# A change to a kernel

A Trainium2 kernel in Tile. Each change is traced through the code before it is run; then its result is given, and at the end why.

## The inputs

From the reference program:

~~~python
D_MODEL = 1024
BATCH = 1
SEQ = 512
DEPTH = 1
MIX_WIDTH = 512
FOX_HEAD_DIM = 64
FOX_HEADS = MIX_WIDTH // FOX_HEAD_DIM
FOX_BLOCK = 128
HGRN_KEY_DIM = 64
HGRN_HEADS = MIX_WIDTH // HGRN_KEY_DIM
HGRN_VAL_DIM = MIX_WIDTH // HGRN_HEADS
HGRN_CHUNK = 64
RWKV_HEAD_DIM = 64
RWKV_HEADS = MIX_WIDTH // RWKV_HEAD_DIM
RWKV_DECAY_RANK = 64
RWKV_ICLR_RANK = 64
RWKV_VRES_RANK = 32
RWKV_GATE_RANK = 128
RWKV_LN_EPS = 64e-5
N_BRANCH = 3
D_FF = 2816
CONV_WIDTH = 3
NORM_EPS = 1e-6
MASK_VALUE = -1e30
LOG_FLOOR = 1e-30
FOX_SIZES = (MIX_WIDTH, MIX_WIDTH, MIX_WIDTH, FOX_HEADS)
HGRN_SIZES = (MIX_WIDTH, MIX_WIDTH, MIX_WIDTH, MIX_WIDTH)
RWKV_SIZES = (MIX_WIDTH, MIX_WIDTH, MIX_WIDTH, RWKV_DECAY_RANK, RWKV_ICLR_RANK, RWKV_GATE_RANK)
GATE_SIZES = (D_MODEL, D_MODEL, D_MODEL)
GROUP_SIZES = (sum(FOX_SIZES), sum(HGRN_SIZES), sum(RWKV_SIZES), sum(GATE_SIZES))
N_IN = sum(GROUP_SIZES)
kernel_name = 'hybrid_fox_hgrn2_rwkv7_block'
_first_inputs = setup_inputs
~~~

The reference program's inputs, by name, type and shape:

~~~text
x: float32 [1, 512, 1024]
c: float32 [1, 1024]
w_ada: float32 [1, 1024, 6144]
b_ada: float32 [1, 6144]
norm1_g: float32 [1, 1024]
norm2_g: float32 [1, 1024]
w_in: float32 [1, 1024, 8456]
fox_b_f: float32 [1, 8]
fox_q_gain: float32 [1, 64]
fox_k_gain: float32 [1, 64]
hgrn_lb: float32 [1, 512]
hgrn_o_gain: float32 [1, 64]
rwkv_mu: float32 [1, 1792]
rwkv_w0: float32 [1, 512]
rwkv_w2: float32 [1, 64, 512]
rwkv_a0: float32 [1, 512]
rwkv_a2: float32 [1, 64, 512]
rwkv_g2: float32 [1, 128, 512]
rwkv_k_k: float32 [1, 512]
rwkv_k_a: float32 [1, 512]
rwkv_r_k: float32 [1, 8, 64]
rwkv_ln_w: float32 [1, 512]
rwkv_ln_b: float32 [1, 512]
rwkv_vres_down: float32 [0, 1024, 32]
rwkv_vres_mu: float32 [0, 32]
rwkv_v0: float32 [0, 512]
rwkv_v2: float32 [0, 32, 512]
w_branch: float32 [1, 3, 512, 1024]
w_out: float32 [1, 1024, 1024]
w_up: float32 [1, 1024, 5632]
conv_w: float32 [1, 3, 5632]
conv_b: float32 [1, 5632]
w_down: float32 [1, 2816, 1024]
~~~

## The kernel

This version passes the check below. Parts that the changes do not touch are left out, as marked.

~~~python
import math
from contextlib import ExitStack
import concourse.bass as bass
import concourse.tile as tile
from concourse import mybir
from concourse._compat import with_exitstack
F32 = mybir.dt.float32
F32R = mybir.dt.float32r
I32 = mybir.dt.int32
AF = mybir.ActivationFunctionType
ALU = mybir.AluOpType
AX = mybir.AxisListType
PSUM = bass.MemoryType.PSUM
DRAM = bass.MemoryType.DRAM
D, S, W, DFF = 1024, 512, 512, 2816
FOX0, HG0, RW0, GA0 = 0, 1544, 3592, 5384
EXPM = math.exp(-0.5)
CONST_COLS = [("ident", 128), ("sel", 128), ("gmask0", 128), ("gmask1", 128), ("tri", 128), ("bones", 128),
              ("hind", 2), ("half16", 2), ("half32", 2), ("id64", 64), ("sel8", 8), ("i16", 256), ("causal", 512)]
CONST_OFF, _o = {}, 0
for _n, _w in CONST_COLS:
    CONST_OFF[_n] = (_o, _o + _w)
    _o += _w
NCONST = _o
EARLY = 256
LEVELS = (1, 2, 4, 8, 16, 32)
ROWS = [("b_ada", 48), ("norm1_g", 8), ("norm2_g", 8), ("rwkv_mu", 14), ("rwkv_w0", 4), ("rwkv_a0", 4),
        ("rwkv_k_k", 4), ("rwkv_k_a", 4), ("rwkv_r_k", 4), ("rwkv_ln_w", 4), ("rwkv_ln_b", 4),
        ("hgrn_lb", 4), ("c", 8), ("fox_q_gain", 1), ("fox_k_gain", 1), ("hgrn_o_gain", 1), ("fox_b_f", 1)]
ROW_OFF, _o = {}, 0
for _n, _w in ROWS:
    ROW_OFF[_n] = _o
    _o += _w
NROWS = _o
@with_exitstack
def block_kernel(ctx: ExitStack, tc: tile.TileContext, I, out, dbg=None, upto=99):
    nc = tc.nc
    sync, v, s, g, pe = nc.sync, nc.vector, nc.scalar, nc.gpsimd, nc.tensor
    P = 128
    cp = ctx.enter_context(tc.tile_pool(name="c", bufs=1))
    hp = ctx.enter_context(tc.tile_pool(name="h", bufs=1))
    wp = ctx.enter_context(tc.tile_pool(name="w", bufs=3))
    bp = ctx.enter_context(tc.tile_pool(name="b", bufs=1))
    dp = ctx.enter_context(tc.tile_pool(name="d", bufs=1, space=DRAM))
    psm = ctx.enter_context(tc.tile_pool(name="psm", bufs=3, space=PSUM))
    psb = ctx.enter_context(tc.tile_pool(name="psb", bufs=5, space=PSUM))
    NP2 = 62
    WB = (3, 6, 6)
    LO_POOL = 3
    ADAB = 4
    LAT = (0.5, 2.5)
    MORDER = (1, 0, 2)
    cnt = [0]
    def nm(n):
        cnt[0] += 1
        return f"{n}_{cnt[0]}"
    def T2(n, shape=(P, 512), dt=F32):
        return bp.tile(list(shape), dt, tag="p2", bufs=NP2, name=nm(n))
    def small(n, shape, bufs=2):
        return bp.tile(list(shape), F32, tag="sm_" + n, bufs=bufs, name=nm(n))
    clk = [0.0]
    def mm(o, lhsT, rhs, start=True, stop=True):
        n = rhs.free_size() if hasattr(rhs, "free_size") else math.prod(rhs.shape[1:])
        if rhs.dtype == F32R:
            clk[0] += n / 2400
        else:
            half = (0.5 if lhsT.shape[0] <= 64 else 1.0) * (0.25 if math.prod(lhsT.shape[1:]) <= 32 else 1.0)
            clk[0] += half * max(0.17, n / 600)
        pe.matmul(o, lhsT=lhsT, rhs=rhs, start=start, stop=stop)
    def transpose(o, i, idn):
        clk[0] += 0.11 if i.shape[0] > 64 else 0.07
        pe.transpose(o, i, idn)
    avail = {}
    def need(*keys):
        for k in keys:
            while k not in avail:
                yield None
        t = max(avail[k][0] for k in keys) - clk[0]
        if t > 0:
            yield t
        return [avail[k][1] for k in keys]
    def post(key, val, lat=0.0):
        avail[key] = (clk[0] + lat, val)
    def run(streams):
        live = [[gen, 0.0, False] for gen in streams]
        while live:
            done = False
            for st in live:
                if st[1] > clk[0] + 1e-9:
                    continue
                c0, n0 = clk[0], len(avail)
                try:
                    lat = next(st[0])
                except StopIteration:
                    live.remove(st)
                    done = True
                    break
                if lat is None and c0 == clk[0] and n0 == len(avail):
                    continue
                lat = lat or 0.0
                st[1] = clk[0] + (lat * LAT[0] + LAT[1] if lat else 0.0)
                done = True
                break
            if not done:
                later = [st[1] for st in live if st[1] > clk[0] + 1e-9]
                assert later, "streams wait for each other"
                clk[0] = min(later)
    def PSM():
        return psm.tile([P, 512], F32, tag="mm", name=nm("mm"))
    def PSB():
        return psb.tile([P, 512], F32, tag="br", name=nm("br"))
    def dump(name, ap_sb, ap_dram):
        if dbg is not None and name in dbg:
            sync.dma_start(ap_dram(dbg[name]), ap_sb)
    def bc(ap, axis, shape):
        return ap.unsqueeze(axis).broadcast_to(list(shape))
    def as3(t, b):
        return t.rearrange("p (a b) -> p a b", b=b)
    con = cp.tile([P, NCONST], F32, name="con")
    lmask = cp.tile([P, 6, 64], I32, name="lmask")
    sync.dma_start(con[:, 0:EARLY], I["consts"][:, 0:EARLY])
    def K(n):
        a, b = CONST_OFF[n]
        return con[:, a:b]
    ident = K("ident")
    rows = cp.tile([P, 128], F32, name="rows")
    g.memset(rows, 0.0)
    for n, w in ROWS:
        o = ROW_OFF[n]
        src = I[n]
        q = sync if n in ("c", "b_ada", "norm1_g") else s
        if n == "fox_b_f":
            q.dma_start(rows[o:o + 1, 0:8], src)
        elif w == 1:
            for hh in range(2):
                q.dma_start(rows[o:o + 1, hh * 64:hh * 64 + 64], src)
        else:
            src = src.rearrange("l (a b) -> (l a) b", b=128) if n != "rwkv_r_k" else src.rearrange(
                "l (a e) d -> (l a) (e d)", e=2)
            q.dma_start(rows[o:o + w, :], src)
    ps0 = PSB()
    pe.transpose(ps0[:, :128], rows, ident)
    cols = cp.tile([P, 128], F32, name="cols")
    v.tensor_copy(cols, ps0[:, :128])
    def C(n, j=0, k=1):
        o = ROW_OFF[n] + j
        return cols[:, o:o + k]
    neghalf = cp.tile([P, 64], F32, name="neghalf")
    g.memset(neghalf, -0.5)
    xt = [[T2("x") for _ in range(2)] for _ in range(4)]
    sig_c = small("sigc", [P, 8])
    s.activation(sig_c, C("c", 0, 8), AF.Sigmoid)
    cs = small("cs", [P, 8])
    v.tensor_tensor(out=cs, in0=sig_c, in1=C("c", 0, 8), op=ALU.mult)
    cb = cp.tile([P, 8, 32], F32, name="cb")
    v.tensor_copy(cb, bc(cs, 2, [P, 8, 32]))
    modc = cp.tile([P, 48], F32, name="modc")
    def ada_load(j):
        raws = []
        for k in range(8):
            raw = wp.tile([P, 512], F32, tag="ada", bufs=ADAB, name=nm("ada"))
            sync.dma_start(raw, I["w_ada"][0, k * P:(k + 1) * P, j * 512:(j + 1) * 512])
            raws.append(raw)
        return raws
    def ada_mm(raws, ps):
        for k in range(8):
            q = k % 4
            mm(ps[32 * q:32 * q + 32, :], cb[:, k, :], raws[k], k < 4, k >= 4)
            yield 0.0
    def ada_cols(j, part):
        ps = PSB()
        for q in range(4):
            mm(ps[:, q:q + 1], part[:, q * P:(q + 1) * P], K("sel")[:, 0:1])
        v.tensor_tensor(out=modc[:, 4 * j:4 * j + 4], in0=ps[:, 0:4], in1=C("b_ada", 4 * j, 4), op=ALU.add)
    def ada_first(j):
        ps = PSB()
        for _ in ada_mm(ada_load(j), ps):
            pass
        part = T2("adap")
        v.tensor_copy(part, ps)
        ada_cols(j, part)
    ada_first(2)
    ada_first(0)
    for tt in range(4):
        for hf in range(2):
            sync.dma_start(xt[tt][hf], I["x"][0, tt * P:(tt + 1) * P, hf * 512:(hf + 1) * 512])
    ada_first(3)
    ada_first(1)
    sync.dma_start(con[:, EARLY:], I["consts"][:, EARLY:])
    sync.dma_start(lmask, I["masks"].rearrange("p (a b) -> p a b", b=64))
    tri = K("tri")
    def rstd_of(ss, n, eps, dst, w):
        g.tensor_scalar(out=dst, in0=ss, scalar1=1.0 / n, scalar2=eps, op0=ALU.mult, op1=ALU.add)
        g.tensor_tensor(out=dst, in0=dst, in1=neghalf[:, :w], op=ALU.pow)
    hhi = hp.tile([P, 8, 512], F32R, tag="hhi", name="hhi")
    hlo = hp.tile([P, 8, 512], F32R, tag="hlo", name="hlo")
    def norm_transposed(xsrc, gname, sc_j, sh_j, hi, lo):
        sc = small("scg", [P, 8])
        v.scalar_tensor_tensor(out=sc, in0=modc[:, sc_j:sc_j + 8], scalar=1.0, in1=C(gname, 0, 8),
                               op0=ALU.add, op1=ALU.mult)
        xn = []
        for tt in range(4):
            ss = small("ss", [P, 2], 4)
            for hf in range(2):
                junk = T2("junk")
                s.activation(junk, xsrc[tt][hf], AF.Square, accum_out=ss[:, hf:hf + 1])
            v.tensor_tensor(out=ss[:, 0:1], in0=ss[:, 0:1], in1=ss[:, 1:2], op=ALU.add)
            r = small("r", [P, 1], 4)
            rstd_of(ss[:, 0:1], D, 1e-6, r, 1)
            pair = []
            for hf in range(2):
                t = T2("xn")
                v.tensor_scalar_mul(t, xsrc[tt][hf], r)
                pair.append(t)
            xn.append(pair)
        for k in range(8):
            ps = PSB()
            for tt in range(4):
                pe.transpose(ps[:, tt * P:(tt + 1) * P], xn[tt][k // 4][:, (k % 4) * P:(k % 4 + 1) * P], ident)
            hf32 = T2("hf")
            s.activation(hf32, ps, AF.Identity, bias=modc[:, sh_j + k:sh_j + k + 1], scale=sc[:, k:k + 1])
            v.tensor_copy(hi[:, k, :], hf32)
            v.tensor_tensor(out=lo[:, k, :], in0=hf32, in1=hi[:, k, :].bitcast(F32), op=ALU.subtract)
    norm_transposed(xt, "norm1_g", 8, 0, hhi, hlo)
    for k in range(8):
        dump("h", hhi[:, k, :].bitcast(F32), lambda d: d[k * P:(k + 1) * P, :])
    nld = [0]
    def split(raw, shape, leng):
        hi = wp.tile(list(shape), F32R, tag="whi", bufs=WB[1], name=nm("whi"))
        lo = wp.tile(list(shape), F32R, tag="wlo", bufs=WB[2], name=nm("wlo"))
        s.activation(hi, raw, AF.Copy)
        (g if leng == "g" else v).tensor_tensor(out=lo, in0=raw, in1=hi.bitcast(F32), op=ALU.subtract)
        return hi, lo
    def load(src, r0, nr, c0, ncol):
        nld[0] += 1
        sh = [P, nr // P, ncol]
        raw = wp.tile(sh, F32, tag="raw", bufs=WB[0], name=nm("raw"))
        sync.dma_start(raw, src[r0:r0 + nr, c0:c0 + ncol].rearrange("(k p) n -> p k n", p=P))
        return split(raw, sh, "g" if nld[0] % LO_POOL == 0 else "v")
    def load8(src, c0):
        out_ = []
        for hf in range(2):
            hi, lo = load(src, hf * 512, 512, c0, P)
            out_ += [(hi[:, k, :], lo[:, k, :]) for k in range(4)]
        return out_
    def mm3(ps, lh, ll, rh, rl, first, last):
        mm(ps, lh, rh, first, False)
        mm(ps, lh, rl, False, False)
        mm(ps, ll, rh, False, last)
    w_in = I["w_in"][0]
    HS = [slice(0, 64), slice(64, 128)]
    def chunk_tokens(src, dst):
        ps = PSB()
        for tt in range(4):
            transpose(ps[:, tt * P:(tt + 1) * P], src[:, tt * P:(tt + 1) * P], ident)
        for par in range(2):
            pv = ps[HS[par]].rearrange("p (c e b) -> p c e b", e=2, b=64)
            for hh in range(2):
                for d in dst:
                    s.activation(d(hh, par), pv[:, :, hh, :], AF.Copy)
    def head_rstd(pss, n, eps, dst):
        v.tensor_scalar(out=dst, in0=pss, scalar1=1.0 / n, scalar2=eps, op0=ALU.mult, op1=ALU.add)
        g.tensor_tensor(out=dst, in0=dst, in1=neghalf[:, :dst.shape[-1]], op=ALU.pow)
    def head_spread(rn):
        rnx = T2("rnx")
        v.tensor_copy(as3(rnx, 64), bc(rn, 2, [P, 8, 64]))
        return rnx
    def head_bcast(rnx):
        psr = PSB()
        for tt in range(4):
            transpose(psr[:, tt * P:(tt + 1) * P], rnx[:, tt * P:(tt + 1) * P], ident)
        return psr
    def head_ss(sq):
        pss = PSB()
        for tt in range(4):
            mm(pss[:, 2 * tt:2 * tt + 2], sq[:, tt * P:(tt + 1) * P], K("hind"))
        return pss[:, 0:8]
    lbm = small("lbm", [P, 4])
    lbe = small("lbe", [P, 4])
    lbr = small("lbr", [P, 4])
    lb = small("lb", [P, 4])
    omlb = small("omlb", [P, 4])
    v.tensor_tensor(out=lbm, in0=C("hgrn_lb", 0, 4), in1=C("hgrn_lb", 0, 4), op=ALU.subtract)
    s.activation(lbe, lbm, AF.Exp)
    v.reciprocal(lbr, lbe)
    v.tensor_tensor(out=lbr, in0=lbr, in1=lbe, op=ALU.mult)
    v.tensor_tensor(out=lb, in0=lbr, in1=lbr, op=ALU.subtract)
    v.tensor_scalar(out=omlb, in0=lb, scalar1=-1.0, scalar2=1.0, op0=ALU.mult, op1=ALU.add)
    def split_y(y):
        hi, lo = T2("yhi", dt=F32R), T2("ylo", dt=F32R)
        s.activation(hi, y, AF.Copy)
        g.tensor_tensor(out=lo, in0=y, in1=hi.bitcast(F32), op=ALU.subtract)
        return hi, lo
    def hgrn(gi):
        sig, q = yield from need(("hf", gi), ("hq", gi))
        gate = T2("gate")
        v.tensor_scalar(out=gate, in0=sig, scalar1=omlb[:, gi:gi + 1], scalar2=lb[:, gi:gi + 1],
# ... lines 298 to 306 left out
        for c in range(8):
            mm(psd[0:64, 2 * c:2 * c + 2], pr[:, c * 64:(c + 1) * 64], K("hind"))
        dg = small("dg", [P, 8])
        pdv = psd[0:64, 0:16].rearrange("p (c e) -> p c e", e=2)
        for hh in range(2):
# ... lines 312 to 335 left out
        V = T2("V", [P, 8, 64])
        kt = T2("ktok", [P, 8, 64])
        for src, dst in ((vi, V), (kb, kt)):
# ... lines 339 to 341 left out
        ps = PSB()
# ... lines 343 to 351 left out
        ps = PSB()
# ... lines 353 to 361 left out
        ss = small("oss", [P, 8])
# ... lines 363 to 369 left out
        ps = PSB()
# ... lines 371 to 391 left out
                v.scalar_tensor_tensor(out=t, in0=ps, scalar=C("hgrn_o_gain"), in1=sg, op0=ALU.mult, op1=ALU.mult)
        post((n, gi), t, 1.5)
    ncum = dp.tile([2, 8, 512], F32, name="ncum")
    qg8 = small("qg8", [P, 1], 1)
    v.tensor_scalar(out=qg8, in0=C("fox_q_gain"), scalar1=0.125, scalar2=0.0, op0=ALU.mult, op1=ALU.add)
# ... lines 397 to 400 left out
        ps = PSB()
        for ip, part in enumerate((hhi, hlo)):
# ... lines 403 to 409 left out
        ps = PSB()
        mm(ps[0:8, :], K("sel8"), fp)
        z = T2("z", [8, 512])
        v.tensor_scalar(out=z, in0=ps[0:8, :], scalar1=C("fox_b_f")[0:8, :], scalar2=0.0, op0=ALU.add, op1=ALU.add)
# ... lines 414 to 417 left out
        s.activation(nz, nz, AF.Ln, bias=1.0)
# ... lines 419 to 428 left out
    def fox_evac(n, gi, ps):
        raw = T2(n)
        s.activation(raw, ps, AF.Copy)
        post((n, gi), raw, 1.0)
    def fox(gi):
        rn = small("qkr", [P, 2, 8])
        raws = yield from need(("fq", gi), ("fk", gi))
# ... lines 436 to 442 left out
        QK = []
# ... lines 444 to 461 left out
        ps = PSB()
        for tt in range(4):
            transpose(ps[:, tt * P:(tt + 1) * P], vc[:, tt * P:(tt + 1) * P], ident)
        V = T2("fv")
# ... lines 466 to 468 left out
        for tt in range(4):
            n = (tt + 1) * P
            PTs, Ls = [], []
            for hh in range(2):
                QT, KT = QK[hh], QK[2 + hh]
                ps = PSB()
                mm(ps[:, :n], QT[:, tt * P:(tt + 1) * P], KT[:, :n])
                L = T2("L")
# ... lines 477 to 494 left out
            for hh in range(2):
# ... lines 496 to 498 left out
                PT = T2("PT")
# ... lines 500 to 520 left out
    ones64 = cp.tile([P, 64], F32, name="ones64")
# ... lines 522 to 525 left out
    v.tensor_scalar(out=omka, in0=C("rwkv_k_a", 0, 4), scalar1=-1.0, scalar2=1.0, op0=ALU.mult, op1=ALU.add)
    def rwkv_evac(n, j, ps):
        t = T2(n)
        s.activation(t, ps, AF.Identity, scale=omu[:, j:j + 1], bias=0.0)
        v.scalar_tensor_tensor(out=t[:, 1:], in0=ps[:, :511], scalar=C("rwkv_mu", j), in1=t[:, 1:],
                               op0=ALU.mult, op1=ALU.add)
        lat = 1.8
        if n == "rwa":
            s.activation(t[0:64, :], t[0:64, :], AF.Tanh)
            lat = 2.5
        if n == "rg":
            s.activation(t, t, AF.Sigmoid)
            lat = 2.5
        post((n, j % 4 if j < 12 else 0), t, lat)
    def f2(ap):
        return ap.rearrange("p a b -> p (a b)")
    def dview(t, off, dims):
        flat = t if len(t.shape) == 1 else t.rearrange("a b -> (a b)")
        base = flat[0:1]
        return bass.AP(base.tensor, base.offset + off, dims)
    def rwkv_a(gi):
# ... lines 547 to 553 left out
        s.activation(a, psa, AF.Sigmoid, bias=C("rwkv_a0", gi))
# ... lines 555 to 557 left out
        s.activation(sg, psw, AF.Sigmoid, bias=C("rwkv_w0", gi))
        sq = T2("ksq")
        s.activation(sq, kx, AF.Square, scale=C("rwkv_k_k", gi))
# ... lines 561 to 576 left out
        s.activation(wx, sg, AF.Exp, scale=-EXPM)
        wi = T2("wi")
        s.activation(wi, cum, AF.Exp, scale=EXPM)
        s.activation(cum, cum, AF.Exp, scale=-EXPM)
# ... lines 581 to 588 left out
        AR, BK = [], []
        for hf in range(2):
# ... lines 591 to 601 left out
        rk = T2("rk")
        v.scalar_tensor_tensor(out=rk, in0=rx, scalar=C("rwkv_r_k", gi), in1=kx, op0=ALU.mult, op1=ALU.mult)
        yield 3.0
        G, BT = [[None, None], [None, None]], []
        Ld = T2("Ld", [P, 8, 64])
        for hf in range(2):
# ... lines 608 to 616 left out
        d1 = dp.tile([8 * 8320], F32, tag="d1", bufs=2, name=nm("d1"))
        for hh in range(2):
# ... lines 619 to 622 left out
        XZ = T2("XZ", [64, 2, 16, 16])
        X = XZ[:, 0, :, :]
# ... lines 625 to 631 left out
        for hh in range(2):
# ... lines 633 to 648 left out
        d2 = dp.tile([2, 8 * 2048], F32, tag="d2", bufs=2, name=nm("d2"))
# ... lines 650 to 653 left out
        UV = [T2("UV", [P, 4, 2, 64]) for _ in range(2)]
        MV = [T2("MV", [P, 4, 2, 64]) for _ in range(2)]
# ... lines 656 to 658 left out
        Q = [slice(32 * q, 32 * q + 32) for q in range(4)]
# ... lines 660 to 664 left out
        ps = PSB()
# ... lines 666 to 671 left out
        ps = PSB()
# ... lines 673 to 683 left out
        ps = PSB()
# ... lines 685 to 688 left out
        for hh in range(2):
            s.activation(Y32[Q[2 * hh + 1]], ps[Q[2 * hh + 1], 0:256].rearrange("p (c j) -> p c j", j=32), AF.Copy)
        yield 0.8
        ps = PSB()
# ... lines 693 to 695 left out
        for hh in range(2):
# ... lines 697 to 702 left out
    def rwkv_b(gi):
# ... lines 704 to 767 left out
        ps = PSB()
        for c in range(8):
            for hh in range(2):
                mm(ps[HS[hh], c * 64:(c + 1) * 64], xc[HS[hh], c, :], ident[HS[hh], HS[hh]])
        psg = PSB()
        mm(psg, g2[:, gs], sgl)
        y = T2("yr")
        s.activation(y, ps, AF.Identity, scale=C("rwkv_ln_w", gi), bias=C("rwkv_ln_b", gi))
        yield 0.7
        v.tensor_tensor(out=y, in0=y, in1=bv, op=ALU.add)
        v.tensor_tensor(out=y, in0=y, in1=psg, op=ALU.mult)
        yield 1.2
        dump("yr", y, lambda d: d[gi * P:(gi + 1) * P, :])
        post(("y", 2, gi), y, 0.0)
    gt1 = [T2("gt1") for _ in range(2)]
    gt2 = [T2("gt2") for _ in range(2)]
    mg = []
    def proj(c0, evac, *arg, after=None):
        def compute(w):
            ps = PSM()
            for k in range(8):
                mm3(ps, w[k][0], w[k][1], hhi[:, k, :], hlo[:, k, :], k == 0, k == 7)
                yield 0.0
            evac(*arg, ps)
        return lambda: load8(w_in, c0), compute, after
    def gate_evac(key, ps):
        t = T2("gt")
        s.activation(t, ps, AF.Sigmoid)
        post(key, t)
    def ysplit(i):
        def compute(_):
            for k in range(4):
                y, = yield from need(("y", i, k))
                hi, lo = T2("yhi", dt=F32R), T2("ylo", dt=F32R)
                s.activation(hi, y, AF.Copy)
                (g if k % 2 else v).tensor_tensor(out=lo, in0=y, in1=hi.bitcast(F32), op=ALU.subtract)
                post(("ys", i, k), (hi, lo))
        return lambda: None, compute, [("y", i, k) for k in range(4)]
    def merge(i, mt, first):
        def compute(w):
            whi, wlo = w
            y = []
            for k in range(4):
                y += yield from need(("ys", i, k))
            ps = PSM()
            for k in range(4):
                mm3(ps, whi[:, k, :], wlo[:, k, :], y[k][0], y[k][1], k == 0, k == 3)
                yield 0.0
            gt, = yield from need(("gate", i, mt))
            if first:
                mg.append(T2("mg"))
                v.tensor_tensor(out=mg[mt], in0=ps, in1=gt, op=ALU.mult)
            else:
                v.tensor_tensor(out=gt, in0=ps, in1=gt, op=ALU.mult)
                g.tensor_tensor(out=mg[mt], in0=mg[mt], in1=gt, op=ALU.add)
        return lambda: load(I["w_branch"][0, i], 0, 512, mt * P, P), compute, [("y", i, k) for k in range(4)] + [("gate", i, mt)]
    ones = cp.tile([P, P], F32, name="ones")
    g.memset(ones, 1.0)
    def ada_stream():
        yield 60.0
        for j in (6, 7, 8, 9, 4, 5, 10, 11):
            raws = ada_load(j)
            acc = T2("adac")
            yield 3.0
            for k in range(8):
                if k == 0:
                    v.tensor_scalar(out=acc, in0=raws[k], scalar1=cs[:, 0:1], scalar2=0.0, op0=ALU.mult, op1=ALU.add)
                else:
                    v.scalar_tensor_tensor(out=acc, in0=raws[k], scalar=cs[:, k:k + 1], in1=acc, op0=ALU.mult, op1=ALU.add)
                yield 3.0
            ps = PSB()
            if 6 <= j < 10:
                for q in range(4):
                    mm(ps[:, q:q + 1], acc[:, q * P:(q + 1) * P], ones[:, 0:1])
                v.tensor_tensor(out=modc[:, 4 * j:4 * j + 4], in0=ps[:, 0:4], in1=C("b_ada", 4 * j, 4), op=ALU.add)
            else:
                bb = T2("bb")
                sync.dma_start(bb, I["b_ada"][0:1, j * 512:(j + 1) * 512].partition_broadcast(P)[:, 0, :])
                mm(ps, ones, acc)
                dst = (gt1 if j < 6 else gt2)[j % 2]
                v.tensor_tensor(out=dst, in0=ps, in1=bb, op=ALU.add)
            yield 3.0
    def big(jobs):
        def pick():
            for i, job in enumerate(jobs):
                if all(k in avail for k in job[2]):
                    del jobs[i]
                    return job, job[0]()
            return None
        nxt = None
        while jobs or nxt:
            if nxt is None:
                nxt = pick()
            if nxt is None:
                yield None
                continue
            cur, nxt = nxt, pick()
            yield from cur[0][1](cur[1])
            yield 0.0
    jobs = [proj(RW0 + 12 * P, rwkv_evac, "rwa", 12, after=[])]
    for gi in range(4):
        def gate(n):
            return [(n, gi - 1)] if gi else []
        for n, j in (("rk", 4 + gi), ("rr", gi), ("rv", 8 + gi)):
            jobs.append(proj(RW0 + j * P, rwkv_evac, n, j, after=gate("rwkv_a")))
        for n, o in (("hf", 512), ("hq", 0), ("hi", 1024), ("hg", 1536)):
            jobs.append(proj(HG0 + o + gi * P, hgrn_evac, n, gi, after=gate("hgrn")))
        if gi == 0:
            jobs.append(proj(RW0 + 13 * P, rwkv_evac, "rg", 13, after=[]))
        for n, o in (("fq", 0), ("fk", 512), ("fv", 1024)):
            jobs.append(proj(FOX0 + o + gi * P, fox_evac, n, gi, after=gate("fox")))
    first, late = True, [("fox", 3)]
    for i in MORDER:
        jobs.append(ysplit(i))
        jobs += [proj(GA0 + i * D + mt * P, gate_evac, ("gate", i, mt), after=late) for mt in range(8)]
        late = late + [("y", i, k) for k in range(4)]
        jobs += [merge(i, mt, first) for mt in range(8)]
        first = False
    def each(f):
        for gi in range(4):
            post((f.__name__, gi), None)
            yield from f(gi)
    def foxes():
        yield from fox_decay()
        yield from each(fox)
    run([each(rwkv_b), each(rwkv_a), each(hgrn), foxes(), ada_stream(), big(jobs)])
    for k in range(8):
        dump("mg", mg[k], lambda d: d[k * P:(k + 1) * P, :])
    mhi = hp.tile([P, 8, 512], F32R, tag="hhi", name="mhi")
    mlo = hp.tile([P, 8, 512], F32R, tag="hlo", name="mlo")
    for k in range(8):
        s.activation(mhi[:, k, :], mg[k], AF.Copy)
        v.tensor_tensor(out=mlo[:, k, :], in0=mg[k], in1=mhi[:, k, :].bitcast(F32), op=ALU.subtract)
    wo = []
    for k in range(8):
        for q in range(2):
            raw = wp.tile([P, 512], F32, tag="raw", bufs=WB[0], name=nm("wo"))
            sync.dma_start(raw, I["w_out"][0, k * P:(k + 1) * P, q * 512:(q + 1) * 512])
            hi, lo = T2("wohi", dt=F32R), T2("wolo", dt=F32R)
            s.activation(hi, raw, AF.Copy)
            (g if q else v).tensor_tensor(out=lo, in0=raw, in1=hi.bitcast(F32), op=ALU.subtract)
            wo.append((hi, lo))
    x1 = [[T2("x1") for _ in range(2)] for _ in range(4)]
    for tt in range(4):
        for hf in range(2):
            sync.dma_start(x1[tt][hf], I["x"][0, tt * P:(tt + 1) * P, hf * 512:(hf + 1) * 512])
    for tt in range(4):
        tsl = slice(tt * P, (tt + 1) * P)
        for q in range(2):
            ps = PSM()
            for k in range(8):
                mm3(ps, mhi[:, k, tsl], mlo[:, k, tsl], wo[2 * k + q][0], wo[2 * k + q][1], k == 0, k == 7)
            t = T2("t1")
            v.tensor_tensor(out=t, in0=ps, in1=gt1[q], op=ALU.mult)
            xs = x1[tt][q]
            g.tensor_tensor(out=xs, in0=xs, in1=t, op=ALU.add)
    for tt in range(4):
        for q in range(2):
            dump("x1", x1[tt][q], lambda d: d[tt * P:(tt + 1) * P, q * 512:(q + 1) * 512])
    h2hi = hp.tile([P, 8, 512], F32R, tag="hhi", name="h2hi")
    h2lo = hp.tile([P, 8, 512], F32R, tag="hlo", name="h2lo")
    norm_transposed(x1, "norm2_g", 32, 24, h2hi, h2lo)
    cw_rows = T2("cw_rows", [44, 4, 128])
    s.dma_start(cw_rows[:, 0:3, :], I["conv_w"][0].rearrange("w (j p) -> j w p", p=P))
    s.dma_start(cw_rows[:, 3, :], I["conv_b"][0].rearrange("(j p) -> j p", p=P))
    cw = cp.tile([P, 4, 44], F32, name="cw")
    ps = PSB()
    for i in range(4):
        pe.transpose(ps[:, i * 44:(i + 1) * 44], cw_rows[:, i, :], ident[0:44, 0:44])
    v.tensor_copy(cw, as3(ps[:, 0:176], 44))
    w_up = I["w_up"][0]
    ACT = []
    for j in range(22):
        us = []
        for part in range(2):
            jj = part * 22 + j
            w = load8(w_up, jj * P)
            ps = PSM()
            for k in range(8):
                mm3(ps, w[k][0], w[k][1], h2hi[:, k, :], h2lo[:, k, :], k == 0, k == 7)
            u = T2("u")
            s.activation(u, ps, AF.Identity, scale=cw[:, 2, jj:jj + 1], bias=cw[:, 3, jj:jj + 1])
            v.scalar_tensor_tensor(out=u[:, 1:], in0=ps[:, :511], scalar=cw[:, 1, jj:jj + 1], in1=u[:, 1:], op0=ALU.mult, op1=ALU.add)
            v.scalar_tensor_tensor(out=u[:, 2:], in0=ps[:, :510], scalar=cw[:, 0, jj:jj + 1], in1=u[:, 2:], op0=ALU.mult, op1=ALU.add)
            us.append(u)
        sg = T2("sg")
        s.activation(sg, us[1], AF.Sigmoid)
        v.tensor_tensor(out=us[1], in0=us[1], in1=sg, op=ALU.mult)
        v.tensor_tensor(out=us[0], in0=us[0], in1=us[1], op=ALU.mult)
        ahi, alo = T2("ahi", dt=F32R), T2("alo", dt=F32R)
        s.activation(ahi, us[0], AF.Copy)
        v.tensor_tensor(out=alo, in0=us[0], in1=ahi.bitcast(F32), op=ALU.subtract)
        ACT.append((ahi, alo))
    acc = [PSM() for _ in range(3)] + [PSB() for _ in range(5)]
    w_down = I["w_down"][0]
    for k in range(22):
        for q in range(2):
            whi, wlo = load(w_down, k * P, P, q * 512, 512)
            for tt in range(4):
                tsl = slice(tt * P, (tt + 1) * P)
                mm3(acc[tt * 2 + q], ACT[k][0][:, tsl], ACT[k][1][:, tsl], whi[:, 0, :], wlo[:, 0, :], k == 0, k == 21)
    for tt in range(4):
        for q in range(2):
            t = T2("t2")
            v.tensor_tensor(out=t, in0=acc[tt * 2 + q], in1=gt2[q], op=ALU.mult)
            xs = x1[tt][q]
            v.tensor_tensor(out=t, in0=xs, in1=t, op=ALU.add)
            sync.dma_start(out[0, tt * P:(tt + 1) * P, q * 512:(q + 1) * 512], t)
def _constants(np):
    i = np.arange(128)
    c = {}
    c["ident"] = np.eye(128)
    sel = np.zeros((128, 128))
    sel[::32, :] = 1
    c["sel"] = sel
    sp, tp = i[:, None] % 64, i[None, :] % 64
    rho = i[None, :] >= 64
    m = np.where(rho, sp <= tp, sp < tp).astype(np.float64)
    off = (i[:, None] % 64) // 16 != (i[None, :] % 64) // 16
    for hh in range(2):
        own = (i[:, None] // 64 == hh) & (i[None, :] < 64)
        c[f"gmask{hh}"] = np.where(own & ~off, 0.0, m)
    c["half16"] = (i[:, None] % 32) // 16 == np.arange(2)[None, :]
    c["half32"] = (i[:, None] % 64) // 32 == np.arange(2)[None, :]
    c["tri"] = i[:, None] <= i[None, :]
    c["bones"] = (i[:, None] // 64) == (i[None, :] // 64)
    c["hind"] = (i[:, None] // 64) == np.arange(2)[None, :]
    c["id64"] = (i[:, None] % 64) == np.arange(64)[None, :]
    c["sel8"] = (i[:, None] % 32) == np.arange(8)[None, :]
    c["i16"] = np.broadcast_to(np.eye(16).reshape(1, 256), (128, 256))
    c["causal"] = np.concatenate([np.zeros((128, 384)), np.where(i[None, :] > i[:, None], -1e30, 0.0)], axis=1)
    con = np.concatenate([np.asarray(c[n], np.float32).reshape(128, w) for n, w in CONST_COLS], axis=1)
    masks = []
    s_, t_ = i[:, None] % 64, np.arange(64)[None, :]
    for mm in LEVELS:
        masks.append((s_ // (2 * mm) == t_ // (2 * mm)) & (t_ % (2 * mm) >= mm) & (s_ % (2 * mm) < mm))
    return np.ascontiguousarray(con), np.ascontiguousarray(np.concatenate(masks, axis=1).astype(np.int32))
_INS = ['x', 'c', 'w_ada', 'b_ada', 'norm1_g', 'norm2_g', 'w_in', 'fox_b_f', 'fox_q_gain', 'fox_k_gain',
        'hgrn_lb', 'hgrn_o_gain', 'rwkv_mu', 'rwkv_w0', 'rwkv_w2', 'rwkv_a0', 'rwkv_a2', 'rwkv_g2',
        'rwkv_k_k', 'rwkv_k_a', 'rwkv_r_k', 'rwkv_ln_w', 'rwkv_ln_b', 'w_branch', 'w_out', 'w_up',
        'conv_w', 'conv_b', 'w_down']
def kernel(**inputs):
# ... lines 1010 to 1013 left out
    from concourse.bass_utils import run_bass_kernel_spmd as _run
    nc = _bacc.Bacc("TRN2", target_bir_lowering=False, num_devices=1)
    arrays, aps = {}, {}
    feeds = {n: _np.ascontiguousarray(inputs[n]) for n in _INS}
    feeds["consts"], feeds["masks"] = _constants(_np)
    for name, a in feeds.items():
        arrays[f"in_{name}_dram"] = a
        aps[name] = nc.dram_tensor(f"in_{name}_dram", a.shape, _mybir.dt.from_np(a.dtype), kind="ExternalInput").ap()
    out = nc.dram_tensor("out_0_dram", (1, S, D), F32, kind="ExternalOutput").ap()
    with _tile.TileContext(nc) as tc:
        block_kernel(tc, aps, out)
    r = _run(nc, [arrays], core_ids=[0])
    return r.results[0]["out_0_dram"]
~~~

## The check

Each version is built for the chip and then run in the instruction-level simulator with its race detector on. The run must end, and the outputs must be finite and agree with the reference within bounds. A version can fail by a data race, a semaphore race, a deadlock, NaN or inf, wrong values, a read of memory that it has not written, or a refusal by the build. The simulator fills memory that was never written with NaN and refuses most reads of bytes that still belong to an earlier tile. Tile gives a tile its slot at its first write; tiles of one tag take their slots in the order in which the code first writes them, while other ready work may be reordered; a deadlock over slots is found when the kernel is built.

## Change 1, to the kernel above

~~~diff
--- before.py
+++ after.py
@@ -15,23 +15,23 @@
 D, S, W, DFF = 1024, 512, 512, 2816
 FOX0, HG0, RW0, GA0 = 0, 1544, 3592, 5384
 EXPM = math.exp(-0.5)
-CONST_COLS = [("ident", 128), ("sel", 128), ("gmask0", 128), ("gmask1", 128), ("tri", 128), ("bones", 128),
+CONST_COLS = [("ident", 128), ("gmask0", 128), ("gmask1", 128), ("bones", 128),
               ("hind", 2), ("half16", 2), ("half32", 2), ("id64", 64), ("sel8", 8), ("i16", 256), ("causal", 512)]
 CONST_OFF, _o = {}, 0
 for _n, _w in CONST_COLS:
     CONST_OFF[_n] = (_o, _o + _w)
     _o += _w
 NCONST = _o
-EARLY = 256
 LEVELS = (1, 2, 4, 8, 16, 32)
 ROWS = [("b_ada", 48), ("norm1_g", 8), ("norm2_g", 8), ("rwkv_mu", 14), ("rwkv_w0", 4), ("rwkv_a0", 4),
         ("rwkv_k_k", 4), ("rwkv_k_a", 4), ("rwkv_r_k", 4), ("rwkv_ln_w", 4), ("rwkv_ln_b", 4),
-        ("hgrn_lb", 4), ("c", 8), ("fox_q_gain", 1), ("fox_k_gain", 1), ("hgrn_o_gain", 1), ("fox_b_f", 1)]
+        ("hgrn_lb", 4), ("fox_q_gain", 1), ("fox_k_gain", 1), ("hgrn_o_gain", 1), ("fox_b_f", 1)]
 ROW_OFF, _o = {}, 0
 for _n, _w in ROWS:
     ROW_OFF[_n] = _o
     _o += _w
 NROWS = _o
+NFIRST = 56
 @with_exitstack
 def block_kernel(ctx: ExitStack, tc: tile.TileContext, I, out, dbg=None, upto=99):
     nc = tc.nc
@@ -118,112 +118,117 @@
         return t.rearrange("p (a b) -> p a b", b=b)
     con = cp.tile([P, NCONST], F32, name="con")
     lmask = cp.tile([P, 6, 64], I32, name="lmask")
-    sync.dma_start(con[:, 0:EARLY], I["consts"][:, 0:EARLY])
+    crow = cp.tile([8, P], F32, name="crow")
+    sync.dma_start(crow, I["c"].rearrange("l (a b) -> (l a) b", b=P))
+    sync.dma_start(con[:, 0:P], I["consts"][:, 0:P])
     def K(n):
         a, b = CONST_OFF[n]
         return con[:, a:b]
     ident = K("ident")
-    rows = cp.tile([P, 128], F32, name="rows")
-    g.memset(rows, 0.0)
-    for n, w in ROWS:
-        o = ROW_OFF[n]
-        src = I[n]
-        q = sync if n in ("c", "b_ada", "norm1_g") else s
-        if n == "fox_b_f":
-            q.dma_start(rows[o:o + 1, 0:8], src)
-        elif w == 1:
-            for hh in range(2):
-                q.dma_start(rows[o:o + 1, hh * 64:hh * 64 + 64], src)
-        else:
-            src = src.rearrange("l (a b) -> (l a) b", b=128) if n != "rwkv_r_k" else src.rearrange(
-                "l (a e) d -> (l a) (e d)", e=2)
-            q.dma_start(rows[o:o + w, :], src)
-    ps0 = PSB()
-    pe.transpose(ps0[:, :128], rows, ident)
-    cols = cp.tile([P, 128], F32, name="cols")
-    v.tensor_copy(cols, ps0[:, :128])
+    neghalf = cp.tile([P, 64], F32, name="neghalf")
+    g.memset(neghalf, -0.5)
+    ones = cp.tile([P, P], F32, name="ones")
+    g.memset(ones, 1.0)
+    cols = cp.tile([P, NROWS], F32, name="cols")
     def C(n, j=0, k=1):
         o = ROW_OFF[n] + j
         return cols[:, o:o + k]
-    neghalf = cp.tile([P, 64], F32, name="neghalf")
-    g.memset(neghalf, -0.5)
-    xt = [[T2("x") for _ in range(2)] for _ in range(4)]
-    sig_c = small("sigc", [P, 8])
-    s.activation(sig_c, C("c", 0, 8), AF.Sigmoid)
-    cs = small("cs", [P, 8])
-    v.tensor_tensor(out=cs, in0=sig_c, in1=C("c", 0, 8), op=ALU.mult)
-    cb = cp.tile([P, 8, 32], F32, name="cb")
-    v.tensor_copy(cb, bc(cs, 2, [P, 8, 32]))
+    def load_rows(names, first):
+        rows = T2("rows", [P, P])
+        if not first:
+            g.memset(rows, 0.0)
+        base = 0 if first else NFIRST
+        for n, w in names:
+            o = ROW_OFF[n] - base
+            src = I[n]
+            if n == "fox_b_f":
+                sync.dma_start(rows[o:o + 1, 0:8], src)
+            elif w == 1:
+                for hh in range(2):
+                    sync.dma_start(rows[o:o + 1, hh * 64:hh * 64 + 64], src)
+            else:
+                src = src.rearrange("l (a b) -> (l a) b", b=128) if n != "rwkv_r_k" else src.rearrange(
+                    "l (a e) d -> (l a) (e d)", e=2)
+                sync.dma_start(rows[o:o + w, :], src)
+        return rows
+    def put_rows(rows, first):
+        a, b = (0, NFIRST) if first else (NFIRST, NROWS)
+        ps = PSB()
+        pe.transpose(ps[:, 0:b - a], rows[0:b - a, :], ident[0:b - a, 0:b - a])
+        v.tensor_copy(cols[:, a:b], ps[:, 0:b - a])
     modc = cp.tile([P, 48], F32, name="modc")
-    def ada_load(j):
+    def ada_load(j, start=False):
         raws = []
         for k in range(8):
-            raw = wp.tile([P, 512], F32, tag="ada", bufs=ADAB, name=nm("ada"))
+            raw = T2("ada") if start else wp.tile([P, 512], F32, tag="ada", bufs=ADAB, name=nm("ada"))
             sync.dma_start(raw, I["w_ada"][0, k * P:(k + 1) * P, j * 512:(j + 1) * 512])
             raws.append(raw)
         return raws
-    def ada_mm(raws, ps):
-        for k in range(8):
-            q = k % 4
-            mm(ps[32 * q:32 * q + 32, :], cb[:, k, :], raws[k], k < 4, k >= 4)
-            yield 0.0
-    def ada_cols(j, part):
-        ps = PSB()
-        for q in range(4):
-            mm(ps[:, q:q + 1], part[:, q * P:(q + 1) * P], K("sel")[:, 0:1])
-        v.tensor_tensor(out=modc[:, 4 * j:4 * j + 4], in0=ps[:, 0:4], in1=C("b_ada", 4 * j, 4), op=ALU.add)
-    def ada_first(j):
-        ps = PSB()
-        for _ in ada_mm(ada_load(j), ps):
-            pass
-        part = T2("adap")
-        v.tensor_copy(part, ps)
-        ada_cols(j, part)
-    ada_first(2)
-    ada_first(0)
+    ada_raw = {2: ada_load(2, True)}
+    rows0 = load_rows(ROWS[:2], True)
+    ada_raw[0] = ada_load(0, True)
+    xt = [[T2("x") for _ in range(2)] for _ in range(4)]
     for tt in range(4):
         for hf in range(2):
             sync.dma_start(xt[tt][hf], I["x"][0, tt * P:(tt + 1) * P, hf * 512:(hf + 1) * 512])
-    ada_first(3)
-    ada_first(1)
-    sync.dma_start(con[:, EARLY:], I["consts"][:, EARLY:])
-    sync.dma_start(lmask, I["masks"].rearrange("p (a b) -> p a b", b=64))
-    tri = K("tri")
+    ps0 = PSB()
+    pe.transpose(ps0[:, 0:8], crow, ident[0:8, 0:8])
+    ccol = small("ccol", [P, 8], 1)
+    v.tensor_copy(ccol, ps0[:, 0:8])
+    cs = small("cs", [P, 8], 1)
+    s.activation(cs, ccol, AF.Sigmoid)
+    v.tensor_tensor(out=cs, in0=cs, in1=ccol, op=ALU.mult)
+    cb = cp.tile([P, 8, 32], F32, name="cb")
+    v.tensor_copy(cb, bc(cs, 2, [P, 8, 32]))
+    sel = cp.tile([P, 1], F32, name="sel")
+    v.tensor_reduce(out=sel, in_=ident.rearrange("p (a b) -> p a b", b=32)[:, :, 0], axis=AX.X, op=ALU.add)
+    def ada_put(j, ps):
+        v.tensor_tensor(out=modc[:, 4 * j:4 * j + 4], in0=ps[:, 0:4], in1=C("b_ada", 4 * j, 4), op=ALU.add)
+    def ada_first(j):
+        ps = PSM()
+        for k in range(8):
+            q = k % 4
+            mm(ps[32 * q:32 * q + 32, :], cb[:, k, :], ada_raw[j][k], k < 4, k >= 4)
+        part = T2("adap")
+        v.tensor_copy(part, ps)
+        ps = PSM()
+        for q in range(4):
+            mm(ps[:, q:q + 1], part[:, q * P:(q + 1) * P], sel)
+        ada_put(j, ps)
     def rstd_of(ss, n, eps, dst, w):
         g.tensor_scalar(out=dst, in0=ss, scalar1=1.0 / n, scalar2=eps, op0=ALU.mult, op1=ALU.add)
         g.tensor_tensor(out=dst, in0=dst, in1=neghalf[:, :w], op=ALU.pow)
     hhi = hp.tile([P, 8, 512], F32R, tag="hhi", name="hhi")
     hlo = hp.tile([P, 8, 512], F32R, tag="hlo", name="hlo")
-    def norm_transposed(xsrc, gname, sc_j, sh_j, hi, lo):
-        sc = small("scg", [P, 8])
-        v.scalar_tensor_tensor(out=sc, in0=modc[:, sc_j:sc_j + 8], scalar=1.0, in1=C(gname, 0, 8),
-                               op0=ALU.add, op1=ALU.mult)
-        xn = []
-        for tt in range(4):
-            ss = small("ss", [P, 2], 4)
-            for hf in range(2):
-                junk = T2("junk")
-                s.activation(junk, xsrc[tt][hf], AF.Square, accum_out=ss[:, hf:hf + 1])
-            v.tensor_tensor(out=ss[:, 0:1], in0=ss[:, 0:1], in1=ss[:, 1:2], op=ALU.add)
-            r = small("r", [P, 1], 4)
-            rstd_of(ss[:, 0:1], D, 1e-6, r, 1)
-            pair = []
-            for hf in range(2):
-                t = T2("xn")
-                v.tensor_scalar_mul(t, xsrc[tt][hf], r)
-                pair.append(t)
-            xn.append(pair)
-        for k in range(8):
-            ps = PSB()
-            for tt in range(4):
-                pe.transpose(ps[:, tt * P:(tt + 1) * P], xn[tt][k // 4][:, (k % 4) * P:(k % 4 + 1) * P], ident)
-            hf32 = T2("hf")
-            s.activation(hf32, ps, AF.Identity, bias=modc[:, sh_j + k:sh_j + k + 1], scale=sc[:, k:k + 1])
-            v.tensor_copy(hi[:, k, :], hf32)
-            v.tensor_tensor(out=lo[:, k, :], in0=hf32, in1=hi[:, k, :].bitcast(F32), op=ALU.subtract)
-    norm_transposed(xt, "norm1_g", 8, 0, hhi, hlo)
-    for k in range(8):
-        dump("h", hhi[:, k, :].bitcast(F32), lambda d: d[k * P:(k + 1) * P, :])
+    def normed(xs):
+        ss = small("ss", [P, 2], 4)
+        for hf in range(2):
+            junk = T2("junk")
+            s.activation(junk, xs[hf], AF.Square, accum_out=ss[:, hf:hf + 1])
+        v.tensor_tensor(out=ss[:, 0:1], in0=ss[:, 0:1], in1=ss[:, 1:2], op=ALU.add)
+        r = small("r", [P, 1], 4)
+        rstd_of(ss[:, 0:1], D, 1e-6, r, 1)
+        pair = []
+        for hf in range(2):
+            t = T2("xn")
+            v.tensor_scalar_mul(t, xs[hf], r)
+            pair.append(t)
+        return pair
+    def modulation(sc, gname, sc_j, ks):
+        v.scalar_tensor_tensor(out=sc[:, ks], in0=modc[:, sc_j + ks.start:sc_j + ks.stop], scalar=1.0,
+                               in1=C(gname, ks.start, ks.stop - ks.start), op0=ALU.add, op1=ALU.mult)
+    def turned(xn, tts, k):
+        ps = PSB()
+        for i, tt in enumerate(tts):
+            pe.transpose(ps[:, i * P:(i + 1) * P], xn[tt][k // 4][:, (k % 4) * P:(k % 4 + 1) * P], ident)
+        return ps
+    def modulated(ps, tts, k, sc, sh_j, hi, lo):
+        n = len(tts) * P
+        tsl = slice(tts[0] * P, tts[0] * P + n)
+        hf32 = T2("hf")
+        s.activation(hf32[:, :n], ps[:, :n], AF.Identity, bias=modc[:, sh_j + k:sh_j + k + 1], scale=sc[:, k:k + 1])
+        v.tensor_copy(hi[:, k, tsl], hf32[:, :n])
+        v.tensor_tensor(out=lo[:, k, tsl], in0=hf32[:, :n], in1=hi[:, k, tsl].bitcast(F32), op=ALU.subtract)
     nld = [0]
     def split(raw, shape, leng):
         hi = wp.tile(list(shape), F32R, tag="whi", bufs=WB[1], name=nm("whi"))
@@ -237,17 +242,48 @@
         raw = wp.tile(sh, F32, tag="raw", bufs=WB[0], name=nm("raw"))
         sync.dma_start(raw, src[r0:r0 + nr, c0:c0 + ncol].rearrange("(k p) n -> p k n", p=P))
         return split(raw, sh, "g" if nld[0] % LO_POOL == 0 else "v")
+    def load4(src, c0, hf):
+        hi, lo = load(src, hf * 512, 512, c0, P)
+        return [(hi[:, k, :], lo[:, k, :]) for k in range(4)]
     def load8(src, c0):
-        out_ = []
-        for hf in range(2):
-            hi, lo = load(src, hf * 512, 512, c0, P)
-            out_ += [(hi[:, k, :], lo[:, k, :]) for k in range(4)]
-        return out_
+        return load4(src, c0, 0) + load4(src, c0, 1)
     def mm3(ps, lh, ll, rh, rl, first, last):
         mm(ps, lh, rh, first, False)
         mm(ps, lh, rl, False, False)
         mm(ps, ll, rh, False, last)
     w_in = I["w_in"][0]
+    ALLT = list(range(4))
+    first_tiles = [RW0 + 12 * P, RW0 + 4 * P, RW0]
+    ada_first(2)
+    ada_raw[3] = ada_load(3, True)
+    put_rows(rows0, True)
+    ada_first(0)
+    xn = [normed(xt[tt]) for tt in range(4)]
+    tps = [turned(xn, ALLT, k) for k in range(4)]
+    sc1 = small("sc1", [P, 8], 1)
+    modulation(sc1, "norm1_g", 8, slice(0, 4))
+    for k in range(4):
+        modulated(tps[k], ALLT, k, sc1, 0, hhi, hlo)
+    fw = [load4(w_in, c0, 0) for c0 in first_tiles]
+    ada_raw[1] = ada_load(1, True)
+    sync.dma_start(con[:, P:], I["consts"][:, P:])
+    rows1 = load_rows(ROWS[2:], False)
+    fps = []
+    ada_first(3)
+    tps = [turned(xn, ALLT, k) for k in range(4, 8)]
+    ada_first(1)
+    modulation(sc1, "norm1_g", 8, slice(4, 8))
+    for k in range(4, 8):
+        modulated(tps[k - 4], ALLT, k, sc1, 0, hhi, hlo)
+    for i in range(3):
+        fps.append(PSM())
+        for k in range(4):
+            mm3(fps[i], fw[i][k][0], fw[i][k][1], hhi[:, k, :], hlo[:, k, :], k == 0, False)
+        fw[i] += load4(w_in, first_tiles[i], 1)
+    put_rows(rows1, False)
+    sync.dma_start(lmask, I["masks"].rearrange("p (a b) -> p a b", b=64))
+    for k in range(8):
+        dump("h", hhi[:, k, :].bitcast(F32), lambda d: d[k * P:(k + 1) * P, :])
     HS = [slice(0, 64), slice(64, 128)]
     def chunk_tokens(src, dst):
         ps = PSB()
@@ -821,8 +857,6 @@
                 v.tensor_tensor(out=gt, in0=ps, in1=gt, op=ALU.mult)
                 g.tensor_tensor(out=mg[mt], in0=mg[mt], in1=gt, op=ALU.add)
         return lambda: load(I["w_branch"][0, i], 0, 512, mt * P, P), compute, [("y", i, k) for k in range(4)] + [("gate", i, mt)]
-    ones = cp.tile([P, P], F32, name="ones")
-    g.memset(ones, 1.0)
     def ada_stream():
         yield 60.0
         for j in (6, 7, 8, 9, 4, 5, 10, 11):
@@ -864,11 +898,19 @@
             cur, nxt = nxt, pick()
             yield from cur[0][1](cur[1])
             yield 0.0
-    jobs = [proj(RW0 + 12 * P, rwkv_evac, "rwa", 12, after=[])]
+    def proj_rest(i, n, j):
+        def compute(_):
+            for k in range(4):
+                w = fw[i][4 + k]
+                mm3(fps[i], w[0], w[1], hhi[:, 4 + k, :], hlo[:, 4 + k, :], False, k == 3)
+                yield 0.0
+            rwkv_evac(n, j, fps[i])
+        return lambda: None, compute, []
+    jobs = [proj_rest(0, "rwa", 12), proj_rest(1, "rk", 4), proj_rest(2, "rr", 0)]
     for gi in range(4):
         def gate(n):
             return [(n, gi - 1)] if gi else []
-        for n, j in (("rk", 4 + gi), ("rr", gi), ("rv", 8 + gi)):
+        for n, j in (("rk", 4 + gi), ("rr", gi), ("rv", 8 + gi))[0 if gi else 2:]:
             jobs.append(proj(RW0 + j * P, rwkv_evac, n, j, after=gate("rwkv_a")))
         for n, o in (("hf", 512), ("hq", 0), ("hi", 1024), ("hg", 1536)):
             jobs.append(proj(HG0 + o + gi * P, hgrn_evac, n, gi, after=gate("hgrn")))
@@ -926,7 +968,11 @@
             dump("x1", x1[tt][q], lambda d: d[tt * P:(tt + 1) * P, q * 512:(q + 1) * 512])
     h2hi = hp.tile([P, 8, 512], F32R, tag="hhi", name="h2hi")
     h2lo = hp.tile([P, 8, 512], F32R, tag="hlo", name="h2lo")
-    norm_transposed(x1, "norm2_g", 32, 24, h2hi, h2lo)
+    xn = [normed(x1[tt]) for tt in range(4)]
+    sc2 = small("sc2", [P, 8], 1)
+    modulation(sc2, "norm2_g", 32, slice(0, 8))
+    for k in range(8):
+        modulated(turned(xn, ALLT, k), ALLT, k, sc2, 24, h2hi, h2lo)
     cw_rows = T2("cw_rows", [44, 4, 128])
     s.dma_start(cw_rows[:, 0:3, :], I["conv_w"][0].rearrange("w (j p) -> j w p", p=P))
     s.dma_start(cw_rows[:, 3, :], I["conv_b"][0].rearrange("(j p) -> j p", p=P))
@@ -977,9 +1023,6 @@
     i = np.arange(128)
     c = {}
     c["ident"] = np.eye(128)
-    sel = np.zeros((128, 128))
-    sel[::32, :] = 1
-    c["sel"] = sel
     sp, tp = i[:, None] % 64, i[None, :] % 64
     rho = i[None, :] >= 64
     m = np.where(rho, sp <= tp, sp < tp).astype(np.float64)
@@ -989,7 +1032,6 @@
         c[f"gmask{hh}"] = np.where(own & ~off, 0.0, m)
     c["half16"] = (i[:, None] % 32) // 16 == np.arange(2)[None, :]
     c["half32"] = (i[:, None] % 64) // 32 == np.arange(2)[None, :]
-    c["tri"] = i[:, None] <= i[None, :]
     c["bones"] = (i[:, None] // 64) == (i[None, :] // 64)
     c["hind"] = (i[:, None] // 64) == np.arange(2)[None, :]
     c["id64"] = (i[:, None] % 64) == np.arange(64)[None, :]
~~~

### Trace

1. The hunks, in order.
 - Constants: `sel` and `tri` leave `CONST_COLS`, `EARLY` goes, `c` leaves `ROWS`, and `NFIRST = 56` arrives.
 - Loads: a new `crow` [8,128], `con[:, 0:P]` first, `ones` moved up, `cols` now [128, NROWS], and `load_rows`/`put_rows` replace the single transpose.
 - `ada_load(start=True)` uses tag `p2`; `ada_raw` holds w_ada tiles; `xt` is loaded after them.
 - `cs`, `cb`, `sel` are rebuilt; `ada_put` and a new `ada_first` use PSM.
 - `norm_transposed` is split into `normed`, `modulation`, `turned`, `modulated`.
 - `load4` arrives, with a new startup sequence, three held PSM tiles `fps`, and late loads of `con[:, P:]` and `lmask`.
 - `proj_rest` replaces the first three projections, norm2 uses the new helpers, and `_constants` drops two entries.

2. Row counts. `b_ada` 48 plus `norm1_g` 8 gives 56, equal to `NFIRST`. The rest is 8 + 14 + 7×4 + 4 + 4 = 58, so NROWS = 114. `rows0` gets DMAs to rows 0:48 and 48:56, all 128 columns, and only `rows[0:56, :]` is transposed. `rows1` is memset before its partial DMAs, and 58 rows are transposed. Both transposes have matching identities, `ident[0:b - a, 0:b - a]`. The shapes close.

3. `crow`. The 1024 values of `c` become 8 rows of 128. The transpose into `ps0[:, 0:8]` uses `ident[0:8, 0:8]`, which lies inside the already loaded `con[:, 0:P]`. `ccol`, then `cs`, then `cb` are written before their readers. VectorE reads PSUM here, which is legal.

4. Is the new `sel` the old column? `ident.rearrange("p (a b) -> p a b", b=32)[:, :, 0]` picks columns 0, 32, 64, 96. Their sum is 1 on partitions 0, 32, 64, 96 and 0 elsewhere, the same as `sel[::32, :] = 1`. The output is fp32 [128,1]. This closes.

5. Matmuls of `ada_first`. For k = 0..3 the output is quadrant k with start True; for k = 4..7 it is the same quadrant with start False. k = 4 adds to quadrant 0 and k = 7 to quadrant 3. The Trainium skill's PSUM page states that the start flag clears bits over the bank and only the written quadrants, so four starts in separate quadrants do not disturb each other. The four following N=1 matmuls are each complete groups and do not accumulate, so their clears lose nothing. The arithmetic is right.

6. Who writes the bias that `ada_put` reads? `ada_put` is
 `v.tensor_tensor(out=modc[:, 4 * j:4 * j + 4], in0=ps[:, 0:4], in1=C("b_ada", 4 * j, 4), op=ALU.add)`.
 `C` returns `cols[:, o:o + k]`, and `ROW_OFF["b_ada"]` is 0. For j = 2 the operand is `cols[:, 8:12]`. The only writer of `cols` is now in `put_rows`: `v.tensor_copy(cols[:, a:b], ps[:, 0:b - a])`. The old `v.tensor_copy(cols, ps0[:, :128])` stood before every `ada_first` and has been removed.

7. The call order is, as printed:
 `ada_first(2)`
 `ada_raw[3] = ada_load(3, True)`
 `put_rows(rows0, True)`
 `ada_first(0)`.
 `ada_first(2)` ends by calling `ada_put(j, ps)` directly; nothing is deferred. So `cols[:, 8:12]` is read in the trace before any instruction has written `cols`. Could dependency tracking move the write ahead? The read comes first in the code, so the later copy is a write after a read and is held behind it. Could `load_rows(ROWS[:2], True)` have supplied it? That call fills the `rows` tile by DMA, not `cols`. The read has no writer on any schedule, and `cols` has not even had the first write that gives it a slot.

8. The remaining ada calls. j = 0 reads `cols[:, 0:4]`, j = 3 reads 12:16 and j = 1 reads 4:8, all after `put_rows(rows0, True)`. `modulation` for k 0..3 reads `modc[:, 8:12]`, which came from the j = 2 put, so the unwritten bias would spread into `sc1` and `hhi`.

9. PSUM slots. PSB: `ps0`, the `put_rows` tile, then four `tps`, each released by its `modulated`; the second four come after the first four's readers are in the code. PSM: three `fps` are opened after `ada_first(1)` and held. The next `PSM()` is in the `rv` projection, after `proj_rest(0, ...)` has been evacuated. No cycle.

10. Weight slots. `fw` takes three `whi`/`wlo` pairs, then three more, six of six. The seventh load takes the pair of `fw[0]`'s first half, whose mm3 readers stand earlier. Tag `p2`: startup makes more than 62 tiles in all, but the eight `ada_raw[2]` tiles have their last readers, and the junk tiles, which nothing reads, their writes, before `ada_raw[1]` is written, so the slots return.

11. Projection split. `fps[i]` opens with `k == 0` and stays open; the rest runs with first False and last at k = 3. Each group owns a bank, so no other start clears it. `put_rows(rows1, False)` precedes the first `C("rwkv_mu", ...)` use in the later code.

12. Removed names. `tri` and `K("sel")` have no remaining printed user; lines left out may hold one, which cannot be decided here.

13. Weighing. Slots, shapes and accumulation close. The read of `cols[:, 8:12]` in the first `ada_put` is certain on every schedule and comes almost at the start. It would become NaN downstream, but the read of never-written bytes is met first. The forecast is a failure by reading unwritten memory.

Verdict before the run: it reads memory that it has not written, or goes out of bounds (chance of passing: 3 in 100).

### Result

The version read memory that it had not written, or went out of bounds.

~~~text
RuntimeError: Attempt to read data for sbuf tensor cols_84 (id: 11) accessed memory that's uninitialized
~~~

## Trying a fix

Step 7 found this fault: the never-written sbuf tensor `cols_84` (id: 11) is `cols`, read at columns 8:12 by `ada_put` inside `ada_first(2)`. The repair must write columns 0:56 first, so `put_rows(rows0, True)` moves ahead; the other printed readers of `cols` already follow their writers.

~~~diff
--- before.py
+++ after.py
@@ -255,7 +255,7 @@
     ALLT = list(range(4))
     first_tiles = [RW0 + 12 * P, RW0 + 4 * P, RW0]
+    put_rows(rows0, True)
     ada_first(2)
     ada_raw[3] = ada_load(3, True)
-    put_rows(rows0, True)
     ada_first(0)
     xn = [normed(xt[tt]) for tt in range(4)]
~~~

`rows0` is loaded before the moved call, and its copy fills `cols[:, 0:56]`, covering all four early bias reads and `norm1_g`. The move adds no tile and uses only the second of five PSB slots. The second copy fills 56:114 before `hgrn_lb` is read. The build already ended, so missing names and a slot deadlock are unlikely. What remains is a fault in the split projections that the early stop hid. Chance of passing: 91 in 100.

The patched version passed the check.

The run confirms that filling columns 0:56 before `ada_first(2)` removes the unwritten read, and that nothing behind it fails the check; the patched version was not run on a chip. The patch cures the fault and keeps the change. The transpose of `rows0` now stands before the matmuls of `ada_first(2)` in the code. Calling `ada_put` for j = 2 after `put_rows(rows0, True)` would be another place to mend.

## Why change 1 failed

The deciding rule is the check's own: a tile's bytes must be written before they are read. Tile keeps a read and a write of the same bytes in the order of the code, so a later write cannot serve an earlier read. Before the change, one copy of all 128 columns stood ahead of every `ada_first`.

A chip would be harmed (not run): the addition takes whatever bytes lie there, and `modc[:, 8:12]` then scales the 128-channel blocks k = 0 to 3 through `modulation`.

The trace in hindsight. The forecast was right. Steps 6 and 7 decided it and hold. The recounts agree: 48 + 8 = 56, the other rows come to 58, NROWS is 114, and tag `p2` makes 70 startup tiles against 62 slots. The patched version differs from the failing one in the place of one call, so its pass settles, for the check, the doubts on PSUM and weight slots, the split projection, and the removed `tri` and `sel` of step 12, which left-out lines had kept open.

To carry over. When one early fill of a tile is split into parts that are filled later, list every read of the tile, also those made inside helpers or through an accessor such as `C(...)`, and check for each call that the fill of the columns it reads stands before it.
